# A change to a kernel

A Trainium2 kernel in Tile. Each change is traced through the code before it is run; then its result is given, and at the end why.

## The inputs

From the reference program:

~~~python
D_MODEL = 1024
BATCH = 1
SEQ = 256
DEPTH = 2
N_EVEN = (DEPTH + 1) // 2
N_ODD = DEPTH // 2
HEAD_DIM = 64
CONV_W = 3
A_W = D_MODEL // 2
B_W = D_MODEL - A_W
POOL_WINDOWS = (2, 4, 8, 16)
N_POOL = len(POOL_WINDOWS)
POOL_G = B_W // N_POOL
EV_IN_W = 3 * A_W + B_W
MIX_W = A_W + B_W
H_FOX = D_MODEL // (2 * HEAD_DIM)
H_MOBA = D_MODEL // (2 * HEAD_DIM)
H_ATT = H_FOX + H_MOBA
ATT_W = H_ATT * HEAD_DIM
OD_IN_W = 3 * ATT_W + H_FOX
ATTN_SCALE = HEAD_DIM ** -0.5
FOX_Q_BLOCK = 128
MOBA_BLOCK = 256
MOBA_TOPK = 3
MOBA_Q_CHUNK = 32
T5_BUCKETS = 32
T5_MAX_DIST = 128
FORGET_BIAS_INIT = 2.0
D_FF = 2816
RMS_EPS = 1e-6
kernel_name = "hybrid_conv_pool_fox_moba_trunk"
_drawn_inputs = setup_inputs
def setup_inputs(seed: int = 0) -> dict:
    key = jax.random.key(seed)
    ks = jax.random.split(key, 17)
    f32 = jnp.float32
    def nrm(k, shape, scale):
        return jax.random.normal(k, shape, f32) * scale
    out_scale = (2 * DEPTH) ** -0.5
    return {
        "x": nrm(ks[0], (BATCH, SEQ, D_MODEL), 1.0),
        "mix_norm_g": 1.0 + nrm(ks[1], (DEPTH, D_MODEL), 0.05),
        "ffn_norm_g": 1.0 + nrm(ks[2], (DEPTH, D_MODEL), 0.05),
        "final_norm_g": 1.0 + nrm(ks[3], (D_MODEL,), 0.05),
        "ev_w_in": nrm(ks[4], (N_EVEN, D_MODEL, EV_IN_W), D_MODEL ** -0.5),
        "ev_conv_w": nrm(ks[5], (N_EVEN, CONV_W, A_W), CONV_W ** -0.5),
        "ev_pool_w": nrm(ks[6], (N_EVEN, N_POOL, POOL_G, POOL_G), POOL_G ** -0.5),
        "ev_pool_scale": 1.0 + nrm(ks[7], (N_EVEN, B_W), 0.1),
        "ev_w_out": nrm(ks[8], (N_EVEN, MIX_W, D_MODEL), MIX_W ** -0.5 * out_scale),
        "od_w_in": nrm(ks[9], (N_ODD, D_MODEL, OD_IN_W), D_MODEL ** -0.5),
        "od_b_f": FORGET_BIAS_INIT + nrm(ks[10], (N_ODD, H_FOX), 0.5),
        "od_w_out": nrm(ks[11], (N_ODD, ATT_W, D_MODEL), ATT_W ** -0.5 * out_scale),
        "rel_bias": nrm(ks[12], (T5_BUCKETS, H_MOBA), 0.5),
        "ffn_w_in": nrm(ks[13], (DEPTH, D_MODEL, 2 * D_FF), D_MODEL ** -0.5),
        "ffn_conv_w": nrm(ks[14], (DEPTH, CONV_W, D_FF), CONV_W ** -0.5),
        "ffn_conv_b": nrm(ks[15], (DEPTH, D_FF), 0.02),
        "ffn_w_out": nrm(ks[16], (DEPTH, D_FF, D_MODEL), D_FF ** -0.5 * out_scale),
    }
def setup_inputs(seed=0):
    import zlib
    import numpy as np
    out = dict(_drawn_inputs(seed))
    spreads = {}
    factors = {'od_b_f': 20.175, 'ffn_conv_b': 7.556}
    for name, (base, spread) in spreads.items():
        noise = np.random.default_rng([zlib.crc32(name.encode()), seed]).standard_normal(out[name].shape)
        drawn = base * np.exp(spread * noise) if base else spread * noise
        out[name] = jnp.asarray(drawn.astype(out[name].dtype))
    for name, factor in factors.items():
        out[name] = (out[name] * factor).astype(out[name].dtype)
    return out
~~~

## The kernel

This version passes the check below.

~~~python
import math
from contextlib import ExitStack
import numpy as np
import concourse.bass as bass
import concourse.tile as tile
from concourse import mybir
from concourse.masks import make_identity
from concourse._compat import with_exitstack
F32 = mybir.dt.float32
F32R = mybir.dt.float32r
AF = mybir.ActivationFunctionType
ALU = mybir.AluOpType
PSUM = bass.MemoryType.PSUM
DRAM = bass.MemoryType.DRAM
P = 128
T = 256
D = 1024
NK = D // P
DFF = 2816
NF = DFF // P
NG = 4
WINDOWS = (2, 4, 8, 16)
PAD = 16
NH = 8
NPAIR = 8
HD = 64
EPS = 1e-6
BIG = 1e30
LAG = 3
WARM = 4
WIDE = 3
NARROW = 5
STAGED = 2
PIECE = 1024
V_MIX, V_FFN, V_FIN, V_EC, V_PS, V_FC, V_FB = 0, 16, 32, 40, 52, 56, 188
V_N = 232
@with_exitstack
def trunk(ctx, tc, a, out):
    nc = tc.nc
    pool = lambda name, bufs, **k: ctx.enter_context(tc.tile_pool(name=name, bufs=bufs, **k))
    ctx.enter_context(tc.manual_schedule())
    const = pool("const", 1)
    stg = pool("stg", 2)
    wip = pool("wip", WIDE)
    wop = pool("wop", NARROW)
    hgp = pool("hgp", 1)
    nrm = pool("nrm", 2)
    drp = pool("drp", 1, space=DRAM)
    psA = pool("psA", 4, space=PSUM)
    psB = pool("psB", 4, space=PSUM)
    order = [4, 5, 6, 7, 0, 1, 2, 3]
    ffn_steps = []
    for f in range(NF):
        ffn_steps.append(("in", f))
        if f >= LAG:
            ffn_steps.append(("out", f - LAG))
    ffn_steps += [("out", f) for f in range(NF - LAG, NF - 2)]
    blocks = []
    def block(key, src, cols, wide):
        blocks.append((key, src, cols, wide))
    def even_out(j):
        block(("eo", j), a["ev_out"][j], D, False)
        block(("eo", j + NG), a["ev_out"][j + NG], D, False)
    for j in range(NG):
        block(("ea", j), a["ev_in"][j, :, 0:2048], 2048, True)
        block(("eb", j), a["ev_in"][j, :, 2048:4096], 2048, True)
        if j == 0:
            block(("pw",), a["ev_pw"], NG * P, False)
        if j >= 2:
            even_out(j - 2)
    even_out(NG - 2)
    even_out(NG - 1)
    def ffn_blocks(l):
        for kind, f in ffn_steps:
            if kind == "in":
                block(("fi", l, f), a["ff_in"][l, f], 2048, True)
            else:
                block(("fo", l, f), a["ff_out"][l, f], D, False)
        for f in (NF - 2, NF - 1):
            block(("fo", l, f), a["ff_out"][l, f], D, False)
    ffn_blocks(0)
    for n in range(2):
        for q in range(2):
            block(("v", n, q), a["od_v"][n, :, q * 2048:(q + 1) * 2048], 2048, True)
        if n == 0:
            block(("wf",), a["od_f"], NK * NH, False)
    for p in order:
        block(("qk", p), a["od_qk"][p], 2048, True)
    for p in order:
        block(("oo", p), a["od_out"][p], D, False)
    ffn_blocks(1)
    done, staged, live = {}, {}, {True: 0, False: 0}
    held = []
    state = {"load": 0, "block": 0, "at": 0}
    def load():
        while state["load"] < min(state["block"] + STAGED, len(blocks)):
            i = state["load"]
            _, src, cols, wide = blocks[i]
            size = 2048 if wide else D
            st = stg.tile([P, size], F32, tag=f"st{size}", name=f"st{i}")
            nc.sync.dma_start(st[:, :cols], src)
            staged[i] = st
            state["load"] += 1
    def room(wide):
        return live[wide] < (WIDE if wide else NARROW)
    def parts(i):
        wide = blocks[i][3]
        size = 2048 if wide else D
        pw = wip if wide else wop
        live[wide] += 1
        return (pw.tile([P, size], F32R, tag=f"hi{size}", name=f"hi{i}"),
                pw.tile([P, size], F32R, tag=f"lo{size}", name=f"lo{i}"))
    def cut(st, hi, lo, s, e):
        nc.scalar.copy(hi[:, s:e], st[:, s:e])
        nc.vector.tensor_sub(lo[:, s:e], st[:, s:e], hi.bitcast(F32)[:, s:e])
    def piece():
        i = state["block"]
        if i == len(blocks):
            return False
        key, _, cols, wide = blocks[i]
        if state["at"] == 0:
            if not room(wide):
                return False
            done[key] = parts(i)
        load()
        s = state["at"]
        e = min(cols, s + PIECE)
        cut(staged[i], *done[key], s, e)
        state["at"] = e
        if e == cols:
            del staged[i]
            state["block"] += 1
            state["at"] = 0
            load()
        return True
    def tick(n=1):
        while n > 0 and piece():
            n -= 1
    def weights(key):
        while state["block"] <= place[key]:
            assert piece(), key
        held.append((key, blocks[place[key]][3]))
        return done.pop(key)
    def free(keep=()):
        for key, wide in held:
            if key not in keep:
                live[wide] -= 1
        held[:] = [x for x in held if x[0] in keep]
    place = {b[0]: i for i, b in enumerate(blocks)}
    dummy = const.tile([P, T], F32, name="dummy")
    nc.vector.memset(dummy, 0.0)
    pw_ = psA.tile([P, 512], F32, tag="ps", name="pwarm")
    for _ in range(WARM):
        nc.tensor.matmul(pw_[:, :T], dummy[:, :P], dummy, start=True, stop=True)
    vec = const.tile([P, V_N], F32, name="vec")
    nc.gpsimd.dma_start(vec[:, :NK], a["vec"][:, :NK])
    ident = const.tile([P, P], F32, name="ident")
    make_identity(nc, ident)
    ones = const.tile([P, 1], F32, name="ones")
    nc.vector.memset(ones, 1.0)
    mhalf = const.tile([P, 2], F32, name="mhalf")
    nc.vector.memset(mhalf, -0.5)
    h = const.tile([P, NK, T], F32, name="h")
    def col(i):
        return vec[:, i:i + 1]
    def new_hg():
        return (hgp.tile([P, NK, T], F32R, tag="hgh", name="hgh"),
                hgp.tile([P, NK, T], F32R, tag="hgl", name="hgl"))
    def scaled_h(hg, b, g0):
        for k in (2 * b, 2 * b + 1):
            scaled_chunk(hg, k, g0)
    def scaled_chunk(hg, k, g0):
        g = col(g0 + k)
        nc.scalar.activation(hg[0][:, k, :], h[:, k, :], AF.Copy, scale=g)
        nc.vector.scalar_tensor_tensor(hg[1][:, k, :], h[:, k, :], g, hg[0].bitcast(F32)[:, k, :],
                                       op0=ALU.mult, op1=ALU.subtract)
    hg = new_hg()
    warm = const.tile([P, 1], F32, name="warm")
    nc.scalar.activation(warm, ones, AF.Square)
    for i in range(2):
        staged[i] = stg.tile([P, 2048], F32, tag="st2048", name=f"st{i}")
        done[blocks[i][0]] = parts(i)
    rc = const.tile([P, PAD], F32, name="rc")
    cuts = []
    for k in range(NK):
        if k < 2:
            nc.sync.dma_start(h[:, k, :], a["xt"][:, k, :])
        elif k % 2 == 0:
            nc.sync.dma_start(h[:, k:k + 2, :], a["xt"][:, k:k + 2, :])
        i, at = k // 4, (k % 4) * 512
        for s, e in ((at, at + 256), (at + 256, at + 512)) if k == 0 else ((at, at + 512),):
            nc.sync.dma_start(staged[i][:, s:e], blocks[i][1][:, s:e])
            cuts.append((k, staged[i], *done[blocks[i][0]], s, e))
    nc.sync.dma_start(vec[:, NK:], a["vec"][:, NK:])
    nc.sync.dma_start(rc, a["rcnt"])
    state["load"] = state["block"] = 2
    load()
    for k in range(NK):
        scaled_chunk(hg, k, V_MIX)
        for c in cuts:
            if c[0] == k:
                cut(*c[1:])
    def mm3(o, wh, wl, xh, xl, start, stop, skip=False):
        nc.tensor.matmul(o, wh, xh, start=start, stop=False, skip_group_check=skip)
        nc.tensor.matmul(o, wh, xl, start=False, stop=False, skip_group_check=skip)
        nc.tensor.matmul(o, wl, xh, start=False, stop=stop, skip_group_check=skip)
    def in_chunk(o, w, base, hg):
        for k in range(NK):
            s = base + k * P
            mm3(o, w[0][:, s:s + P], w[1][:, s:s + P], hg[0][:, k, :], hg[1][:, k, :], k == 0, k == NK - 1)
    def in_pair(z, at, hg):
        for k in range(NK):
            for c in range(2):
                wh, wl = at(k, c)
                mm3(z[:, c, :], wh, wl, hg[0][:, k, :], hg[1][:, k, :], k == 0 and c == 0, k == NK - 1, skip=True)
    def split(pool_, src, scale, name, bufs=None, between=None):
        kw = {} if bufs is None else {"bufs": bufs}
        hi = pool_.tile([P, T], F32R, tag=name + "h", name=name + "h", **kw)
        lo = pool_.tile([P, T], F32R, tag=name + "l", name=name + "l", **kw)
        if scale is None:
            nc.scalar.copy(hi, src)
        else:
            nc.scalar.activation(hi, src, AF.Copy, scale=scale)
        if between is not None:
            between()
        if scale is None:
            nc.vector.tensor_sub(lo, src, hi.bitcast(F32))
        else:
            nc.vector.scalar_tensor_tensor(lo, src, scale, hi.bitcast(F32), op0=ALU.mult, op1=ALU.subtract)
        return hi, lo
    class Acc:
        def __init__(self, ps):
            self.t = [ps.tile([P, 2, T], F32, tag="ps", name=f"acc{b}") for b in range(4)]
            self.first = [True] * NK
        def add(self, dc, w, y, last):
            o = self.t[dc // 2][:, dc % 2, :]
            s = dc * P
            mm3(o, w[0][:, s:s + P], w[1][:, s:s + P], y[0], y[1],
                self.first[dc] and dc % 2 == 0, last, skip=True)
            self.first[dc] = False
        def add_all(self, w, y):
            for dc in range(NK):
                self.add(dc, w, y, False)
    class Stats:
        def __init__(self):
            self.sum = None
        def feed(self, b):
            sq = nrm.tile([P, 2, T], F32, tag="sq", name="sq")
            nc.scalar.activation(sq, h[:, 2 * b:2 * b + 2, :], AF.Square)
            if self.sum is None:
                self.sum = sq
            else:
                s = nrm.tile([P, 2, T], F32, tag="sqs", name="sqs")
                nc.gpsimd.tensor_add(s, self.sum, sq)
                self.sum = s
        def columns(self, ps):
            tot = nrm.tile([P, T], F32, tag="tot", name="tot", bufs=1)
            nc.gpsimd.tensor_add(tot, self.sum[:, 0, :], self.sum[:, 1, :])
            self.p = ps.tile([P, 512], F32, tag="ps", name="pst")
            for i in range(2):
                nc.tensor.matmul(self.p[:, i:i + 1], tot[:, i * P:(i + 1) * P], ones, start=True, stop=True)
            self.rcol = rstd(self.p)
            return self.rcol
        def rows(self):
            for i in range(2):
                nc.tensor.transpose(self.p[:, 256 + i * P:256 + (i + 1) * P],
                                    self.rcol[:, i:i + 1].to_broadcast([P, P]), ident)
            rrow = nrm.tile([P, T], F32, tag="rrow", name="rrow")
            nc.scalar.copy(rrow, self.p[:, 256:512])
            return rrow
    def rstd(p):
        var = nrm.tile([P, 2], F32, tag="var", name="var")
        nc.vector.tensor_scalar(var, p[:, 0:2], 1.0 / D, EPS, op0=ALU.mult, op1=ALU.add)
        rcol = nrm.tile([P, 2], F32, tag="rcol", name="rcol")
        nc.gpsimd.tensor_tensor(rcol, var, mhalf, op=ALU.pow)
        return rcol
    def close(acc, tail, b):
        for dc in (2 * b, 2 * b + 1):
            for i, (w, y) in enumerate(tail):
                acc.add(dc, w, y, i == len(tail) - 1)
        hb = h[:, 2 * b:2 * b + 2, :]
        nc.vector.tensor_add(hb, acc.t[b], hb)
    def boundary(acc, tail, g0):
        st = Stats()
        hg = new_hg()
        for b in range(4):
            close(acc, tail, b)
            scaled_h(hg, b, g0)
            st.feed(b)
        free()
        tick(99)
        return st, hg
    def conv_a(t, u, w0, bias=None):
        if bias is None:
            nc.scalar.activation(t, u, AF.Copy, scale=col(w0 + 2))
        else:
            nc.scalar.activation(t, u, AF.Identity, scale=col(w0 + 2), bias=bias)
    def conv_b(t, u, w0):
        nc.vector.scalar_tensor_tensor(t[:, 1:], u[:, :T - 1], col(w0 + 1), t[:, 1:], op0=ALU.mult, op1=ALU.add)
        nc.vector.scalar_tensor_tensor(t[:, 2:], u[:, :T - 2], col(w0), t[:, 2:], op0=ALU.mult, op1=ALU.add)
    st = Stats()
    for b in range(4):
        st.feed(b)
        tick()
    with tc.tile_pool(name="ev", bufs=2) as ev, tc.tile_pool(name="evc", bufs=1) as evc:
        n_lv = sum(i + 2 for i in range(NG))
        lv = evc.tile([P, n_lv, PAD + T], F32, name="lv")
        nc.gpsimd.memset(lv[:, :, 0:PAD], 0.0)
        ya, yb, pooled = {}, {}, {}
        def at_of(wa, wb, c0):
            def at(k, c):
                w = wa if k < 4 else wb
                s = (k % 4) * 512 + (c0 + c) * P
                return w[0][:, s:s + P], w[1][:, s:s + P]
            return at
        def pool_sums(j, z):
            at = sum(i + 2 for i in range(j))
            nc.vector.tensor_mul(lv[:, at, PAD:], z, rrow)
            for i in range(j + 1):
                s = 1 << i
                nc.gpsimd.tensor_add(lv[:, at + i + 1, PAD:], lv[:, at + i, PAD:], lv[:, at + i, PAD - s:PAD + T - s])
        def pool_less(j):
            at = sum(i + 2 for i in range(j))
            us, cur = lv[:, at, PAD:], at + j + 1
            w = WINDOWS[j]
            pp = ev.tile([P, T], F32, tag="pp", name="pp")
            nc.vector.scalar_tensor_tensor(pp[:, w - 1:], lv[:, cur, PAD + w - 1:], 1.0 / w, us[:, w - 1:],
                                           op0=ALU.mult, op1=ALU.subtract)
            nc.vector.tensor_mul(pp[:, :w - 1], lv[:, cur, PAD:PAD + w - 1], rc[:, :w - 1])
            nc.vector.tensor_sub(pp[:, :w - 1], pp[:, :w - 1], us[:, :w - 1])
            pooled[j] = split(ev, pp, None, "pp_")
        def pool_map(j):
            zp = psA.tile([P, 2, T], F32, tag="ps", name="zp")
            ph = pooled.pop(j)
            mm3(zp[:, 0, :], pwb[0][:, j * P:(j + 1) * P], pwb[1][:, j * P:(j + 1) * P], ph[0], ph[1], True, True)
            yb[j] = split(ev, zp[:, 0, :], col(V_PS + j), "yb", bufs=4)
        def conv_half(j, zx, zy):
            cv = ev.tile([P, T], F32, tag="cv", name="cv")
            nc.vector.tensor_mul(cv, zx[:, 1, :], rrow2)
            nc.vector.tensor_mul(cv, zy[:, 0, :], cv)
            t = ev.tile([P, T], F32, tag="t", name="t")
            conv_a(t, cv, V_EC + 3 * j)
            gb = ev.tile([P, T], F32, tag="gb", name="gb")
            nc.vector.tensor_mul(gb, zy[:, 1, :], rrow)
            conv_b(t, cv, V_EC + 3 * j)
            y = ev.tile([P, T], F32, tag="y", name="y")
            nc.vector.tensor_mul(y, t, gb)
            ya[j] = split(ev, y, None, "ya", bufs=4, between=tick)
        def even_add(j):
            acc.add_all(weights(("eo", j)), ya[j])
            acc.add_all(weights(("eo", j + NG)), yb[j])
            free(keep=[("pw",)] if j < NG - 2 else [])
            tick(99)
        acc = None
        for j in range(NG):
            wa, wb = weights(("ea", j)), weights(("eb", j))
            zx = psA.tile([P, 2, T], F32, tag="ps", name="zx")
            ax, ay = at_of(wa, wb, 0), at_of(wa, wb, 2)
            if j == 0:
                zy = psA.tile([P, 2, T], F32, tag="ps", name="zy")
                for k in range(NK):
                    for c in range(4):
                        z, at = (zx, ax) if c < 2 else (zy, ay)
                        wh, wl = at(k, c % 2)
                        mm3(z[:, c % 2, :], wh, wl, hg[0][:, k, :], hg[1][:, k, :], k == 0 and c % 2 == 0,
                            k == NK - 1, skip=True)
                free()
                pwb = weights(("pw",))
                tick(99)
                zx0, zy0 = zx, zy
                continue
            in_pair(zx, ax, hg)
            if j == 1:
                st.columns(psB)
                tick(2)
            else:
                pool_sums(j, zx[:, 0, :])
                pool_map(j - 1)
            zy = psA.tile([P, 2, T], F32, tag="ps", name="zy")
            in_pair(zy, ay, hg)
            free(keep=[("pw",)])
            if j == 1:
                rrow = st.rows()
                rrow2 = evc.tile([P, T], F32, name="rrow2")
                nc.vector.tensor_mul(rrow2, rrow, rrow)
                pool_sums(0, zx0[:, 0, :])
                pool_sums(1, zx[:, 0, :])
                pool_less(0)
                conv_half(0, zx0, zy0)
            tick(1)
            pool_less(j)
            conv_half(j, zx, zy)
            tick(99)
            if j == 1:
                pool_map(0)
                continue
            if acc is None:
                acc = Acc(psB)
            even_add(j - 2)
        pool_map(NG - 1)
        free()
        even_add(NG - 2)
        tail = [(weights(("eo", NG - 1)), ya[NG - 1]), (weights(("eo", 2 * NG - 1)), yb[NG - 1])]
        st, hg = boundary(acc, tail, V_FFN)
    def ffn(l, st, hg, ps_z, ps_acc, end, aside=None):
        with tc.tile_pool(name=f"ff{l}", bufs=2) as fp:
            acc = Acc(ps_acc)
            ready = {}
            rrow = None
            z0 = None
            def gate(f, z):
                zs = fp.tile([P, 2, T], F32, tag="zs", name="zs")
                nc.vector.tensor_mul(zs, z, rrow[:, None, :].to_broadcast([P, 2, T]))
                t = fp.tile([P, T], F32, tag="t", name="t")
                conv_a(t, zs[:, 0, :], V_FC + (l * NF + f) * 3, bias=col(V_FB + l * NF + f))
                tick()
                conv_b(t, zs[:, 0, :], V_FC + (l * NF + f) * 3)
                s = fp.tile([P, T], F32, tag="s", name="s")
                nc.scalar.activation(s, t, AF.Silu)
                tick()
                y = fp.tile([P, T], F32, tag="y", name="y")
                nc.vector.tensor_mul(y, s, zs[:, 1, :])
                ready[f] = split(fp, y, None, "y_", bufs=5, between=tick)
            for kind, f in ffn_steps:
                if kind == "out":
                    acc.add_all(weights(("fo", l, f)), ready.pop(f))
                    free()
                    tick(99)
                    continue
                w = weights(("fi", l, f))
                z = ps_z.tile([P, 2, T], F32, tag="ps", name="z")
                if f == 0:
                    def at(k, c):
                        s = c * 1024 + k * P
                        return w[0][:, s:s + P], w[1][:, s:s + P]
                    in_pair(z, at, hg)
                    z0 = z
                    free()
                    tick(99)
                    continue
                in_chunk(z[:, 0, :], w, 0, hg)
                if f == 1:
                    st.columns(ps_z)
                    tick(2)
                in_chunk(z[:, 1, :], w, 1024, hg)
                free()
                if f == 1:
                    rrow = st.rows()
                    gate(0, z0)
                gate(f, z)
                tick(99)
                if aside is not None and f == 6:
                    aside()
            tail = [(weights(("fo", l, k)), ready.pop(k)) for k in (NF - 2, NF - 1)]
            return end(acc, tail)
    rowd = drp.tile([NH, P, 384], F32, name="rowd")
    def t5_rows():
        relb = const.tile([32, NH], F32, name="relb")
        nc.gpsimd.dma_start(relb, a["rel_bias"])
        hot = nrm.tile([P, T], F32, tag="tot", name="hot", bufs=1)
        nc.gpsimd.dma_start(hot[:32, :], a["hot"])
        prow = psA.tile([P, 512], F32, tag="ps", name="prow")
        nc.tensor.matmul(prow[:NH, :T], relb, hot[:32, :], start=True, stop=True)
        row = nrm.tile([P, 2, T], F32, tag="sq", name="row")
        row = row.rearrange("p a b -> p (a b)")[:NH, :384]
        nc.gpsimd.memset(row[:, T:], BIG)
        nc.vector.tensor_copy(row[:, :T], prow[:NH, :T])
        nc.gpsimd.dma_start(rowd, row[:, None, :].to_broadcast([NH, P, 384]))
    st, hg = ffn(0, st, hg, psA, psB, lambda acc, tail: boundary(acc, tail, V_MIX + NK), t5_rows)
    with tc.tile_pool(name="od", bufs=2) as od, tc.tile_pool(name="odc", bufs=1) as odc:
        bf = odc.tile([NH, 1], F32, name="bf")
        nc.gpsimd.dma_start(bf, a["od_b_f"])
        va = [odc.tile([P, D], F32, name=f"va{i}") for i in range(2)]
        def values(n):
            pv = [psA.tile([P, 512], F32, tag="ps", name=f"pv{i}") for i in range(2)]
            for q in range(2):
                w = weights(("v", n, q))
                for kk in range(4):
                    k = q * 4 + kk
                    for i in range(2):
                        xh, xl = (x[:, k, i * P:(i + 1) * P] for x in hg)
                        wh, wl = (x[:, kk * 512:(kk + 1) * 512] for x in w)
                        nc.tensor.matmul(pv[i], xh, wh, start=k == 0, stop=False)
                        nc.tensor.matmul(pv[i], xh, wl, start=False, stop=False)
                        nc.tensor.matmul(pv[i], xl, wh, start=False, stop=k == NK - 1)
                    if n == 0 and k == 5:
                        st.columns(psA)
                        tick(2)
                free()
                tick(99)
            for i in range(2):
                nc.scalar.activation(va[i][:, n * 512:(n + 1) * 512], pv[i], AF.Copy, scale=st.rcol[:, i:i + 1])
        values(0)
        rrow = st.rows()
        rq = odc.tile([P, T], F32, name="rq")
        nc.vector.tensor_scalar(rq, rrow, -(HD ** -0.5), None, op0=ALU.mult)
        wf = weights(("wf",))
        pf = psA.tile([P, 512], F32, tag="ps", name="pf")
        for k in range(NK):
            mm3(pf[:NH, :T], wf[0][:, k * NH:(k + 1) * NH], wf[1][:, k * NH:(k + 1) * NH],
                hg[0][:, k, :], hg[1][:, k, :], k == 0, k == NK - 1)
        free()
        xg = odc.tile([NH, T], F32, name="xg")
        nc.vector.tensor_mul(xg, pf[:NH, :T], rrow[:NH, :])
        nc.vector.tensor_scalar(xg, xg, bf, None, op0=ALU.add)
        ab = odc.tile([NH, T], F32, name="ab")
        nc.vector.scalar_tensor_tensor(ab, xg, -1.0, xg, op0=ALU.mult, op1=ALU.max)
        nc.scalar.activation(ab, ab, AF.Exp, scale=-1.0)
        nc.scalar.activation(ab, ab, AF.Ln, bias=1.0)
        tick(2)
        fc = odc.tile([NH, 2, P + T], F32, name="fc")
        nc.gpsimd.memset(fc[:, :, :P], 0.0)
        nc.vector.scalar_tensor_tensor(fc[:, 0, P:], xg, 0.0, ab, op0=ALU.min, op1=ALU.subtract)
        cur = 0
        for i in range(8):
            s = 1 << i
            nc.gpsimd.tensor_add(fc[:, 1 - cur, P:], fc[:, cur, P:], fc[:, cur, P - s:P + T - s])
            cur = 1 - cur
        fd = drp.tile([NH, T], F32, name="fd")
        nc.gpsimd.dma_start(fd, fc[:, cur, P:])
        values(1)
        fq = odc.tile([P, 2 * NH], F32, name="fq")
        def f_columns():
            pq = psA.tile([P, 512], F32, tag="ps", name="pq")
            for i in range(2):
                nc.tensor.transpose(pq[:, i * NH:(i + 1) * NH], fc[:, cur, P + i * P:P + (i + 1) * P],
                                    ident[:NH, :NH])
            nc.vector.tensor_copy(fq, pq[:, :2 * NH])
        def pair_bias(p):
            b = od.tile([P, 2, T], F32, tag="bias", name="bias", bufs=3)
            if p < 4:
                s = fd[:, :]
                src = bass.AP(tensor=s.tensor, offset=s.offset + 2 * p * T, ap=[[0, P], [T, 2], [1, T]])
            else:
                s = rowd[:, :, :]
                src = bass.AP(tensor=s.tensor, offset=s.offset + 127 + (2 * p - NH) * P * 384,
                              ap=[[383, P], [P * 384, 2], [1, T]])
            nc.sync.dma_start(b, src)
            return b
        def fox_bias(hh, fbh):
            nb = od.tile([P, 384], F32, tag="nb", name="nb")
            nc.gpsimd.tensor_scalar(nb[:, :T], fbh, fq[:, NH + hh:NH + hh + 1], None, op0=ALU.subtract)
            nc.gpsimd.tensor_scalar(nb[:, T:], fbh[:, :P], fq[:, hh:hh + 1], None, op0=ALU.subtract)
            nc.gpsimd.affine_select(nb[:, P:].rearrange("p (a b) -> p a b", a=2),
                                    nb[:, P:].rearrange("p (a b) -> p a b", a=2),
                                    pattern=[[0, 2], [-1, P]], compare_op=ALU.is_ge, fill=BIG, base=0,
                                    channel_multiplier=1)
            return nb[:, :T], nb[:, T:]
        def bias_of(p):
            b = pair_bias(p)
            if p < 4:
                return [fox_bias(2 * p + s, b[:, s, :]) for s in range(2)]
            return [(b[:, s, :], b[:, s, P:]) for s in range(2)]
        def scores(qk, bias):
            pr2 = []
            sums = []
            for s in range(2):
                n1, n0 = bias[s]
                qh = qk[s * HD:(s + 1) * HD, 0, :]
                kh = qk[s * HD:(s + 1) * HD, 1, :]
                ps = psB.tile([P, 512], F32, tag="ps", name="ps_s")
                nc.tensor.matmul(ps[:, :T], qh[:, P:], kh, start=True, stop=True)
                nc.tensor.matmul(ps[:, T:384], qh[:, :P], kh[:, :P], start=True, stop=True)
                lg = od.tile([P, 384], F32, tag="lg", name="lg")
                mx = od.tile([P, 2], F32, tag="mx", name="mx")
                nc.vector.tensor_tensor_reduce(lg[:, :T], ps[:, :T], n1, 1.0, 3e38, op0=ALU.add, op1=ALU.min,
                                               accum_out=mx[:, 0:1])
                nc.vector.tensor_tensor_reduce(lg[:, T:], ps[:, T:384], n0, 1.0, 3e38, op0=ALU.add, op1=ALU.min,
                                               accum_out=mx[:, 1:2])
                sm = od.tile([P, 2], F32, tag="sm", name="sm")
                pr = od.tile([P, 384], F32, tag="pr", name="pr", bufs=4)
                nc.scalar.activation(pr[:, :T], lg[:, :T], AF.Exp, scale=-1.0, bias=mx[:, 0:1], accum_out=sm[:, 0:1])
                nc.scalar.activation(pr[:, T:], lg[:, T:], AF.Exp, scale=-1.0, bias=mx[:, 1:2], accum_out=sm[:, 1:2])
                sums.append(sm)
                pr2.append(pr)
            tick()
            for sm, pr in zip(sums, pr2):
                rs = od.tile([P, 2], F32, tag="rs", name="rs")
                nc.vector.reciprocal(rs, sm)
                nc.vector.tensor_scalar(pr[:, :T], pr[:, :T], rs[:, 0:1], None, op0=ALU.mult)
                nc.vector.tensor_scalar(pr[:, T:], pr[:, T:], rs[:, 1:2], None, op0=ALU.mult)
            return pr2
        def turn(pr2):
            out2 = []
            for pr in pr2:
                pt = psB.tile([P, 512], F32, tag="ps", name="ps_t")
                nc.tensor.transpose(pt[:, 0:P], pr[:, T:], ident)
                nc.tensor.transpose(pt[:, P:2 * P], pr[:, 0:P], ident)
                nc.tensor.transpose(pt[:, 2 * P:3 * P], pr[:, P:2 * P], ident)
                ptb = od.tile([P, 384], F32, tag="ptb", name="ptb")
                nc.scalar.copy(ptb, pt[:, :384])
                out2.append(ptb)
            return out2
        def mix(p, ptbs):
            po = psB.tile([P, 512], F32, tag="ps", name="po")
            for s, ptb in enumerate(ptbs):
                hh = 2 * p + s
                o = po[s * HD:(s + 1) * HD]
                nc.tensor.matmul(o[:, :T], va[0][:, hh * HD:(hh + 1) * HD], ptb[:, :T], start=True, stop=False)
                nc.tensor.matmul(o[:, P:T], va[1][:, hh * HD:(hh + 1) * HD], ptb[:, T:], start=False, stop=True)
            ready[p] = split(od, po[:, :T], None, "yo", bufs=8, between=tick)
        ready = {}
        prev = None
        for i, p in enumerate(order):
            if i == 3:
                f_columns()
            bias = bias_of(p)
            w = weights(("qk", p))
            z = psA.tile([P, 2, T], F32, tag="ps", name="zq")
            in_chunk(z[:, 0, :], w, 0, hg)
            in_chunk(z[:, 1, :], w, 1024, hg)
            free()
            qk = od.tile([P, 2, T], F32, tag="qk", name="qk")
            nc.vector.tensor_mul(qk[:, 0, :], z[:, 0, :], rq)
            nc.vector.tensor_mul(qk[:, 1, :], z[:, 1, :], rrow)
            if prev is not None:
                ptbs = turn(prev[1])
            pr2 = scores(qk, bias)
            if prev is not None:
                mix(prev[0], ptbs)
            tick(99)
            prev = (p, pr2)
        acc = Acc(psA)
        def odd_add(i):
            acc.add_all(weights(("oo", order[i])), ready[order[i]])
            free()
            tick(99)
        odd_add(0)
        odd_add(1)
        ptbs = turn(prev[1])
        odd_add(2)
        mix(prev[0], ptbs)
        for i in range(3, NPAIR - 2):
            odd_add(i)
        tail = [(weights(("oo", p)), ready[p]) for p in order[-2:]]
        st, hg = boundary(acc, tail, V_FFN + NK)
    def final(acc, tail):
        with tc.tile_pool(name="fin", bufs=1) as fin:
            pt = [psB.tile([P, 512], F32, tag="ps", name=f"fin{n}") for n in range(4)]
            pc = None
            def norm(b):
                nonlocal pc
                sq = nrm.tile([P, 2, T], F32, tag="sq", name="sq")
                nc.scalar.activation(sq, h[:, 2 * b:2 * b + 2, :], AF.Square)
                if pc is None:
                    pc = psA.tile([P, 512], F32, tag="ps", name="pc")
                for c in range(2):
                    k = 2 * b + c
                    for i in range(2):
                        nc.tensor.matmul(pc[:, i:i + 1], sq[:, c, i * P:(i + 1) * P], ones,
                                         start=k == 0 and i == 0, stop=k == NK - 1, skip_group_check=True)
                for c in range(2):
                    k = 2 * b + c
                    hk = fin.tile([P, T], F32, name=f"hk{k}")
                    nc.scalar.activation(hk, h[:, k, :], AF.Copy, scale=col(V_FIN + k))
                    for i in range(2):
                        at = (k % 4) * P
                        nc.tensor.transpose(pt[2 * i + k // 4][:, at:at + P], hk[:, i * P:(i + 1) * P], ident)
            for b in range(4):
                close(acc, tail, b)
                if b >= 1:
                    norm(b - 1)
            norm(3)
            rcol = rstd(pc)
            o = fin.tile([P, 2, D], F32, name="o")
            for n in range(4):
                i, s = n // 2, (n % 2) * 512
                r = rcol[:, i:i + 1]
                if n % 2 == 0:
                    nc.scalar.activation(o[:, i, s:s + 512], pt[n], AF.Copy, scale=r)
                else:
                    nc.vector.tensor_scalar(o[:, i, s:s + 512], pt[n], r, None, op0=ALU.mult)
                (nc.sync if n % 2 == 0 else nc.scalar).dma_start(out[i, :, s:s + 512], o[:, i, s:s + 512])
    ffn(1, st, hg, psB, psA, final)
def _t5_bucket():
    dist = np.arange(T)
    exact = 16
    d = np.maximum(dist, 1).astype(np.float32)
    lg = exact + (np.log(d / np.float32(exact)) / np.float32(math.log(128 / exact)) * np.float32(16)).astype(np.int32)
    return np.where(dist < exact, dist, np.minimum(lg, 31))
def _layout(i):
    def chunks(w):
        k, f = w.shape
        return w.reshape(k // P, P, f // P, P).transpose(2, 1, 0, 3).reshape(f // P, P, k)
    def cols(v):
        return v.reshape(-1, P).T
    a = {}
    a["xt"] = i["x"][0].T.reshape(NK, P, T).transpose(1, 0, 2)
    fcw = i["ffn_conv_w"].reshape(2, 3, NF, P).transpose(3, 0, 2, 1).reshape(P, -1)
    ecw = i["ev_conv_w"][0].reshape(3, NG, P).transpose(2, 1, 0).reshape(P, -1)
    a["vec"] = np.concatenate([cols(i["mix_norm_g"]), cols(i["ffn_norm_g"]), cols(i["final_norm_g"]), ecw,
                               cols(i["ev_pool_scale"][0]), fcw, cols(i["ffn_conv_b"])], axis=1)
    e = chunks(i["ev_w_in"][0])
    e = np.stack([e[12:16], e[4:8], e[8:12], e[0:4]]).reshape(4, NG, P, NK, P)
    a["ev_in"] = e.transpose(1, 2, 3, 0, 4).reshape(NG, P, 4 * D)
    a["ev_pw"] = i["ev_pool_w"][0].transpose(1, 0, 2).reshape(P, NG * P)
    a["ev_out"] = i["ev_w_out"][0].reshape(NK, P, D)
    ff = []
    for l in range(2):
        c = chunks(i["ffn_w_in"][l])
        ff.append(np.concatenate([c[:NF], c[NF:]], axis=2))
    a["ff_in"] = np.stack(ff)
    a["ff_out"] = i["ffn_w_out"].reshape(2, NF, P, D)
    w = i["od_w_in"][0]
    c = chunks(w[:, :2 * D])
    a["od_qk"] = np.concatenate([c[:NK], c[NK:]], axis=2)
    a["od_v"] = w[:, 2 * D:3 * D].reshape(NK, P, 2, 512).transpose(2, 1, 0, 3).reshape(2, P, NK * 512)
    a["od_f"] = w[:, 3 * D:].reshape(NK, P, NH).transpose(1, 0, 2).reshape(P, NK * NH)
    a["od_out"] = i["od_w_out"][0].reshape(NK, P, D)
    a["od_b_f"] = i["od_b_f"].reshape(NH, 1)
    a["rel_bias"] = i["rel_bias"]
    hot = np.zeros((32, T), np.float32)
    hot[_t5_bucket()[::-1], np.arange(T)] = -1.0
    a["hot"] = hot
    a["rcnt"] = np.broadcast_to((1.0 / np.arange(1, PAD + 1)).astype(np.float32), (P, PAD))
    return a
def kernel(**inputs):
    import concourse.bacc as _bacc
    from concourse.bass_utils import run_bass_kernel_spmd as _run
    inputs = {k: np.asarray(v) for k, v in inputs.items()}
    nc = _bacc.Bacc("TRN2", target_bir_lowering=False, num_devices=1)
    arrays, aps = {}, {}
    for name, v in _layout(inputs).items():
        v = np.ascontiguousarray(v)
        arrays[f"in_{name}"] = v
        aps[name] = nc.dram_tensor(f"in_{name}", v.shape, mybir.dt.from_np(v.dtype), kind="ExternalInput").ap()
    out = nc.dram_tensor("out", (2, P, D), F32, kind="ExternalOutput").ap()
    with tile.TileContext(nc) as tc:
        trunk(tc, aps, out)
    r = _run(nc, [arrays], core_ids=[0])
    return np.asarray(r.results[0]["out"]).reshape(1, T, D)
~~~

## The check

Each version is built for the chip and then run in the instruction-level simulator with its race detector on. The run must end, and the outputs must be finite and agree with the reference within bounds. A version can fail by a data race, a semaphore race, a deadlock, NaN or inf, wrong values, a read of memory that it has not written, or a refusal by the build. The simulator fills memory that was never written with NaN and refuses most reads of bytes that still belong to an earlier tile. Tile gives a tile its slot at its first write; tiles of one tag take their slots in the order in which the code first writes them, while other ready work may be reordered; a deadlock over slots is found when the kernel is built.

## Change 1, to the kernel above

~~~diff
--- before.py
+++ after.py
@@ -30,7 +30,7 @@
 WARM = 4
 WIDE = 3
 NARROW = 5
-STAGED = 2
+STAGED = 3
 PIECE = 1024
 V_MIX, V_FFN, V_FIN, V_EC, V_PS, V_FC, V_FB = 0, 16, 32, 40, 52, 56, 188
 V_N = 232
~~~

### Trace

1. There is one hunk.
 - `STAGED = 2` becomes `STAGED = 3`. It is read only in `load()`, as the bound `state["block"] + STAGED`.
 - It touches pool `stg` (`bufs=2`), tags `st2048` and `st1024`, and the order of DMAs on the sync queue. PSUM, shapes and indices stay as they were.

2. Space: `stg = pool("stg", 2)` is unchanged, so each tag keeps two slots and SBUF does not grow. What grows is the distance by which loads run ahead: blocks `block`, `block+1` and `block+2` are issued while only two slots exist per tag.

3. First trip. Blocks are 0 ea0, 1 eb0, 2 pw, 3 ea1, 4 eb1, 5 ea2. With `state["load"] = state["block"] = 2`, `load()` now issues 2, 3 and 4 rather than 2 and 3. Block 2 takes an `st1024` slot. Block 3 waits for st0 and block 4 for st1.
 Does a DMA written before the readers of the tile it evicts stop the build? The old code already had this for block 3: its load precedes the `cut(*c[1:])` calls that release st0. Those cuts run on scalar and vector and need only earlier sync DMAs plus constants. `vec` and `rc` are also issued before `load()`. So the wait is met later by other engines, and the same reasoning covers block 4. No cycle here.

4. Middle trip, even part and FFN. When block 3 is next, loads 3, 4 and 5 are out, all `st2048`. Load 5 waits for both cuts of block 3 (pieces 0:1024 and 1024:2048).
 Can the cut of block 3 depend on something behind load 5 on sync? It reads st3, loaded earlier, and needs a `wip` slot, which for later wide blocks is freed by matmuls on earlier blocks. The only sync DMAs in these parts are loads; `rel_bias`, `hot` and `rowd` use gpsimd. A later load waits in order behind load 5 but feeds a later cut. This closes for the even part and both FFNs, where wide and narrow also alternate for much of the order.

5. Data safety: could load `i+2` overwrite the staged tile of block `i` before it is read? Each `st{i}` is a separate tile, and Tile orders reuse after all accessors. `staged[i]` is keyed by block, so `cut` reads the right tile. There is neither a race nor a stale read; the cost can only be waiting.

6. Odd part, where sync carries something else: `nc.sync.dma_start(b, src)` in `pair_bias`. The order holds v00, v01, wf, v10, v11, then qk4, qk5, qk6, qk7, qk0, qk1 and so on, eight wide blocks in a row. After the last `free()` and `tick(99)` of `values(1)`, `room(True)` allows `WIDE = 3` live blocks: qk4, qk5 and qk6 are cut. On finishing qk6, `state["block"]` points to qk7 and `load()` issues through qk1.
 The two `st2048` slots belong to qk7 and qk0. The qk1 load waits for release of qk7's stage, hence for both its pieces.

7. Loop trip i=0, p=4. `bias_of(4)` issues its DMA on sync after the qk1 load. `weights(("qk", 4))` cuts nothing new. In `scores`, vector runs `tensor_tensor_reduce(lg[:, :T], ps[:, :T], n1, ...)`, which reads that bias, and scalar runs `Exp` on the result. Only then comes `tick()`, with piece 0 of qk7; its second piece comes at `tick(99)`, after the reciprocal and scalings.
 Is there a cycle? The qk1 load waits for qk7's cuts. Those cuts stand behind the reductions and Exp on vector and scalar. The reductions wait for bias 4, which stands behind the qk1 load on sync. In written order per engine this is closed. With `STAGED = 2` the last load was qk0, whose slot came from the already written cuts of qk6, so bias 4 could go.

8. Can reordering break it? The bias DMA has its own slot (`bufs=3`) and its source is ready, and qk7's cuts need only the slot that qk4 leaves. A scheduler free to hoist either would escape. However, the kernel enters `tc.manual_schedule()`, which by its name keeps the written order per engine; the lines of that mode are not printed. Step 3 is consistent with it, since there the waiting is across engines. The Trainium skill's architecture page says each engine has its own instruction stream and program counter, and that engines meet only through semaphores; if the written order is kept, a stalled sync stream does not pass the bias DMA.

9. Rest: the output DMAs in `final` follow the last load, whose cuts do not need them. No new operand or engine rule arises.

10. Ranking: the slot cycle at the first attention pair is the only fault found. It is certain if written order is kept per engine, and avoidable only by hoisting. Values, races and space are clean. A deadlock over `st2048` slots, reported at build, is the forecast.

Verdict before the run: it deadlocks (chance of passing: 24 in 100).

### Result

The version deadlocked.

~~~text
DeadlockException: Deadlock detected!
Tile st71_3594 (needed by I-3595, InstDMACopy from kernel.py::101) is waiting for a slot of tag 'st2048' of pool 'stg' (bufs=2); all of that tag's slots are held by st69_3475, st70_3562.
If the tiles on a line above must be live at the same time, raise bufs= for their tag or give some of them another tag.
  line 728, in kernel: with tile.TileContext(nc) as tc:
~~~

## Trying a fix

Step 7 found this cycle. `st71` is the load of qk1; `st69` is qk7 and `st70` is qk0, holding both `st2048` slots. `STAGED = 3` puts the waiting load ahead of the first pair's bias DMA on sync. That bias needs a queue without loads; a third 8 KiB slot would strain an SBUF already near 205 of 208 KiB.

~~~diff
--- before.py
+++ after.py
@@ -536,5 +536,5 @@
                 src = bass.AP(tensor=s.tensor, offset=s.offset + 127 + (2 * p - NH) * P * 384,
                               ap=[[383, P], [P * 384, 2], [1, T]])
-            nc.sync.dma_start(b, src)
+            nc.gpsimd.dma_start(b, src)
             return b
         def fox_bias(hh, fbh):
~~~

A stalled qk1 load no longer holds back bias 4, so the reductions, `Exp` and then qk7's cuts can run. On gpsimd the bias waits only for the `fd` or `rowd` write and for readers three pairs back, all written earlier. The remaining sync loads wait for cuts of earlier blocks. Space and PSUM do not change. The new risk is ordering or semaphores between DRAM writes and reads issued from one engine, which Tile should supply. Chance of passing: 90 in 100.

The patched version passed the check.

The run confirms that the build ends and the check passes with the bias on gpsimd; nothing was run on a chip. The patch cures the fault for the check and keeps `STAGED = 3`. The forecast's "waits only for the `fd` or `rowd` write and for readers three pairs back" is false: in written order a bias also follows all earlier gpsimd work, which for pairs 1, 2 and 3 includes the previous pair's `fox_bias`. "That bias needs a queue without loads" is too strict: the cycle needs the bias to stand behind the waiting load, so a bias DMA written ahead of that load on sync would not be held back by it. No other place needs mending.

## Why change 1 failed

The rule, from the code with the message: where the written order is kept, as under `tc.manual_schedule()`, a load waiting for a slot holds back whatever follows it on its queue, so nothing that frees that slot may need what follows. With `STAGED = 2` the last load before the first bias was qk0, whose slot came from qk6, already cut by earlier code, so that load never waited for anything behind it on sync.

On a chip. The build stops while the instructions are being ordered, so no program exists and nothing reaches a chip.

The trace in hindsight. Step 7 decided it, and step 6's count holds. Step 8 rested on lines left out, the meaning of `manual_schedule()`; the result settles that the bias DMA was not moved ahead of the waiting load. The patched version, with only that DMA's queue changed, also supports steps 3, 4 and 9: the deeper prefetch closes elsewhere.

To carry over. When a change lets a load be issued before its slot is free and the written order is kept, find everything that follows the load on its queue and check that freeing the awaited slot does not depend on any of it.
